# A change to a kernel

A Trainium2 kernel in raw Bass. Each change is traced through the code before it is run; then its result is given, and at the end why.

## The inputs

From the reference program:

~~~python
D_MODEL = 1024
BATCH = 1
SEQ = 512
DEPTH = 1
D_MIX = D_MODEL
GLA_HEADS = 4
GLA_DV = D_MIX // 2 // GLA_HEADS
GLA_DK = GLA_DV // 2
GLA_LOWRANK = 16
GLA_TAU = 16.0
GLA_CHUNK = 64
SWA_HEADS = 8
SWA_KV_HEADS = 2
SWA_HD = (D_MIX - GLA_HEADS * GLA_DV) // SWA_HEADS
SWA_WINDOW = 128
D_FF = 2816
CONV_K = 3
EPS = 1e-6
GLA_Q = GLA_HEADS * GLA_DK
GLA_K = GLA_HEADS * GLA_DK
GLA_V = GLA_HEADS * GLA_DV
GLA_R = GLA_HEADS * GLA_DV
SWA_Q = SWA_HEADS * SWA_HD
SWA_K = SWA_KV_HEADS * SWA_HD
SWA_V = SWA_KV_HEADS * SWA_HD
SPLITS = (GLA_Q, GLA_K, GLA_V, GLA_R, GLA_LOWRANK, SWA_Q, SWA_K, SWA_V)
P_IN = sum(SPLITS)
DEPTH_2 = 2
N_MIXERS = 3
HEAD_DIM = 64
BLOCK = 128
D_FF_2 = 4 * D_MODEL
A_HEADS = D_MODEL // HEAD_DIM
A_GROUPS = ((128, 1, 6), (512, 4, 5), (2048, 16, 5))
B_HEADS = D_MODEL // (2 * HEAD_DIM)
C_HEADS = D_MODEL // HEAD_DIM
C_KV_HEADS = 4
C_GROUP = C_HEADS // C_KV_HEADS
GRID_W = 64
ROPE_THETA = 10000.0
AXIS_ROPE_DIM = HEAD_DIM // 2
def setup_inputs(seed=0):
    out = dict(first_inputs(seed))
    for name, value in second_inputs(seed + 1).items():
        if name != "x":
            out[name + "_2"] = value
    return out
def setup_inputs(seed=0):
    import zlib
    import numpy as np
    out = dict(_drawn_inputs(seed))
    spreads = {}
    factors = {'mix_norm': 3.506,
     'b_alpha': 3.941,
     'gla_norm': 7.061,
     'q_norm': 8.0,
     'k_norm': 8.0,
     'sinks': 17.351,
     'ffn_norm': 4.826,
     'conv_b': 4.433,
     'norm_mix_g_2': 5.208,
     'norm_final_g_2': 8.303,
     'b_lambda_2': 4.96,
     'b_subln_g_2': 64.0,
     'norm_mlp_g_2': 8.0}
    for name, (base, spread) in spreads.items():
        noise = np.random.default_rng([zlib.crc32(name.encode()), seed]).standard_normal(out[name].shape)
        drawn = base * np.exp(spread * noise) if base else spread * noise
        out[name] = __import__('jax').numpy.asarray(drawn.astype(out[name].dtype))
    for name, factor in factors.items():
        out[name] = (out[name] * factor).astype(out[name].dtype)
    return out
~~~

## The kernel

This version passes the check below. Parts that the changes do not touch are left out, as marked.

~~~python
import math
from contextlib import ExitStack
import numpy as np
import concourse.bass as bass
from concourse import mybir
F32 = mybir.dt.float32
F32R = mybir.dt.float32r
ALU = mybir.AluOpType
ACT = mybir.ActivationFunctionType
P = 128
S = 512
D = 1024
KD = D // P
NQ = S // P
# ... lines 15 to 20 left out
PAIRS = 8
NEAR = 3
DIL = 4
CHUNK = 64
NCH = S // CHUNK
GH = 4
# ... lines 27 to 30 left out
N_IN = 18
# ... lines 32 to 34 left out
T_IN = 0
T_OUT = T_IN + N_IN
T_MLP1 = T_OUT + N_OUT
T_QKV = [0, 0]
T_WO = [0, 0]
T_MLP2 = [0, 0]
T_DOWN1 = T_MLP1 + N_UP1
_t = T_DOWN1 + N_DOWN1
for _l in range(2):
    T_QKV[_l] = _t
    T_WO[_l] = _t + 3 * PAIRS
    T_MLP2[_l] = T_WO[_l] + KD
    _t = T_MLP2[_l] + 2 * NF2
# ... lines 48 to 59 stand in the diff
IN_AT = {z: t for t, z in enumerate(IN_ORDER)}
SWN_TILES = [Z_SK, Z_SQ, Z_SQ + 1, Z_SQ + 2, Z_SQ + 3]
SWA_AT = 4
TURNS = [Z_SV, "kd0", "kd1", Z_GV, Z_GV + 1, Z_GV + 2, Z_GV + 3]
# ... lines 64 to 77 left out
for _name, _w in [("ident", P), ("flip", P), ("mean_d", P), ("mean_128", P), ("mean_64", P), ("gla_mask", P), ("reset", S)]:
    _ccols[_name] = (_n, _n + _w)
# ... lines 80 to 86 stand in the diff
        def sem(name):
            return ctx.enter_context(nc.semaphore(name))
        lse15 = sb("lse15", [P, 2, NQ, 15])
        small = sb("small", [P, 128])
        grp = sb("grp", [P, 6, NQ, 3])
# ... lines 92 to 96 left out
        xn_hi = sb("xn_hi", [P, KD, S], F32R)
# ... lines 98 to 101 left out
        with nc.sbuf_tensor("ff_space", [P, 2 * KD, S], F32) as early_space:
            with nc.sbuf_tensor("z", [P, N_IN, S], F32) as z, nc.sbuf_tensor("qkv", [P, 2, 3, S], F32) as qkv, \
                    nc.sbuf_tensor("prob", [P, 2, 2, S], F32) as prob, \
                    nc.sbuf_tensor("v_tok", [P, 2, 2, NQ, P], F32) as v_tok:
# ... lines 106 to 109 left out
        tmp = sb("tmp", [P, 4, S])
# ... lines 111 to 118 left out
        ff_hi, ff_lo, zr = arena[:, 0:KD], arena[:, KD:2 * KD], arena[:, 2 * KD:2 * KD + N_IN]
# ... lines 120 to 123 left out
        oT = z[:, 0:KD, :]
        pT = z[:, KD:2 * KD, :].rearrange("p (h k) s -> p h k s", h=2)
        banks = [ctx.enter_context(nc.psum_tensor(f"bank{i}", [P, S], F32)) for i in range(8)]
        G = banks[0:2]
        SC = banks[2:4]
        TR = banks[4:6]
        OB = banks[6]
        MB = banks[7]
        UP = banks[0:4]
        def pcol(name, a=0, b=None):
            s, e = _cols[name]
            return par[:, s + a:(e if b is None else s + b)]
        def ccol(name):
            s, e = _ccols[name]
            return con[:, s:e]
# ... lines 139 to 147 left out
        tile_done = sem("tile_done")
        evac = [sem(f"evac{i}") for i in range(2)]
        x_in_done = [sem(f"x_in{i}") for i in range(len(X_PARTS))]
        const_ready, acc_zero = sem("const_ready"), sem("acc_zero")
        sq_ready, acc_done, ss_done = sem("sq_ready"), sem("acc_done"), sem("ss_done")
# ... lines 153 to 171 left out
        up_done, up_scaled, down_done = sem("up_done"), sem("up_scaled"), sem("down_done")
        out_half = sem("out_half")
# ... lines 174 to 184 stand in the diff
        qk_high, qk_low = sem("qk_high"), sem("qk_low")
        pt_low, v_high = sem("pt_low"), sem("v_high")
# ... lines 187 to 212 left out
        def near(p):
            return p < NEAR
# ... lines 215 to 233 left out
        swa_v = v_tok[:, 0, 0]
        swn_y, swn_a, swn_b = (small[:, a:a + 8] for a in (24, 32, 40))
        neg_sinks = small[:, 56:64]
        acc = tmp[:, 2]
# ... lines 238 to 254 stand in the diff
            def load(m, p_, first=False):
                if not first:
                    sp.wait_ge(lo_ready, 2 * m + p_ - 1)
                if isinstance(m, int):
                    src = weights[2 * m + p_]
                else:
                    src = weights[bass.ds(2 * m + p_, 1)].rearrange("o p c -> (o p) c")
                sp.dma_start(stage[:, p_].rearrange("p k c -> p (k c)"), src).then_inc(stage_full[p_], 16)
            def loads(t0, t1):
                with sp.Fori(t0 // 2, t1 // 2) as m:
                    for p_ in range(2):
                        load(m, p_)
# ... lines 267 to 294 left out
            sp.dma_start(bucket, buckets).then_inc(buckets_in, 16)
# ... lines 296 to 302 left out
            sp.wait_ge(tables_saved, 48)
            sp.wait_ge(swa.maxed, 8 * 4)
            for l, core in enumerate((dil, dif)):
                if l == 1:
# ... lines 307 to 322 stand in the diff
            sp.wait_ge(out_sent, 16 * KD)
        @block.gpsimd
        def _(pool):
            def split_lo(m, p_):
                pool.wait_ge(hi_ready, 2 * m + p_ + 1)
                pool.wait_ge(tile_done, 2 * m + p_ - 1)
# ... lines 329 to 343 left out
            def split_t(t):
                split_lo((T_QKV[1] + t) // 2, t % 2)
# ... lines 346 to 373 left out
        def _(pe):
            skip = [0]
# ... lines 376 to 420 left out
            def tiles(t0, t1, hi, lo, nk=KD, ready=None, n=None):
                if ready is not None:
                    tile(t0 // 2, 0, hi, lo, nk, ready)
                    if n is not None:
                        norm(n)
                    tile(t0 // 2, 1, hi, lo, nk)
                    t0 += 2
                with pe.Fori(t0 // 2, t1 // 2) as m:
                    for p_ in range(2):
                        tile(m, p_, hi, lo, nk)
# ... lines 431 to 761 left out
            def segment(T, t, a, b):
                for j in range(a // 24, (b + 23) // 24):
                    dense(T, t + j, max(a - 24 * j, 0), min(b - 24 * j, 24))
            def layer_a():
                c, T = dil, T_QKV[0]
                E = T // 2 - skip[0]
                def run(p, a, b):
                    segment(T, 3 * p + 2, a, b)
# ... lines 770 to 782 left out
                def score_far(p):
                    projected(p, 1)
                    pe.wait_ge(c.maxed, 8 * p)
                    for n in range(NQ):
                        cols = slice(n * P, (n + 1) * P)
# ... lines 788 to 791 left out
                def turn_p(p, n):
# ... lines 793 to 800 left out
                def turn_far(p):
                    pe.wait_ge(c.copied, far_steps(p))
                    for h in range(2):
                        pe.wait_ge(c.scaled, far_steps(p) + h + 1)
                        for n in range(NQ):
                            mm = pe.transpose(TR[h][:, n * P:(n + 1) * P], far_prob[:, p % 2, h, n], ccol("flip"))
                        mm.then_inc(c.turned, 1)
                def turn_v(p):
                    projected(p, 2)
                    if p:
                        pe.wait_ge(c.v_ready, p)
                    for n in range(NQ):
                        mm = pe.transpose(MB[:, n * P:(n + 1) * P], qkv[:, p % 2, 2, n * P:(n + 1) * P], ident)
                    mm.then_inc(c.vt_done, 1)
                def value(p):
                    pe.wait_ge(c.copied, 8 * (p + 1) if near(p) else far_steps(p + 1))
                    pe.wait_ge(c.v_ready, p + 1)
                    if p:
                        pe.wait_ge(c.o_read, p)
                    for n in range(NQ):
                        a, b = c.ranges(p, n) if near(p) else (n, n + 1)
                        cols = slice(n * P, (n + 1) * P)
# ... lines 823 to 834 stand in the diff
                run(0, 0, 18)
                score(0, 0)
# ... lines 837 to 846 left out
                for p in range(1, NEAR):
                    score(p, 0)
                    run(p, 0, 18)
                    turn_p(p - 1, 3)
# ... lines 851 to 938 stand in the diff
                def run(p, a, b):
                    segment(T, 3 * p + 2, a, b)
                def score(p, n):
                    u = p % 2
                    if 4 * p + n >= 2:
                        pe.wait_ge(c.maxed, 8 * p + 2 * n - 2)
# ... lines 945 to 953 left out
                def turn_p(p, n):
# ... lines 955 to 962 left out
                def turn_v(p):
                    t = 3 * p + 4 if p < PAIRS - 1 else B_V
                    pe.wait_ge(evac[t % 2], E + t // 2 + 1)
                    if p:
                        pe.wait_ge(post_t, p)
                    for n in range(NQ):
                        mm = pe.transpose(OB[:, n * P:(n + 1) * P], qkv[:, p % 2, 2, n * P:(n + 1) * P], ident)
                    mm.then_inc(c.vt_done, 1)
                def value(p):
                    pe.wait_ge(pt_low, 4 * p + 4)
                    pe.wait_ge(c.v_ready, p + 1)
                    for i, (va, pa) in enumerate(((0, 0), (1, 0), (0, 1))):
                        for k in range(NQ):
                            mm = pe.matmul(OB[:], v_split[:, p % 2, va, k], pT_split[:, pa, k], start=(i == 0 and k == 0),
                                           stop=(i == 2 and k == NQ - 1))
                    mm.then_inc(c.o_done, 1)
# ... lines 979 to 988 left out
                def out_first(d):
                    out_part(T + 3 * PAIRS, E + 12, d, 0)
# ... lines 991 to 1023 left out
                pe.wait_ge(post_lo, PAIRS + 4)
# ... lines 1025 to 1028 left out
                value(p - 1)
                dense(T, B_V, 22, 24)
                turn_p(p, 0)
                out_first(0)
# ... lines 1033 to 1040 stand in the diff
                turn_p(p, 3)
                out_first(4)
                value(p)
                out_first(5)
# ... lines 1045 to 1047 left out
                pe.wait_ge(post_lo, 2 * PAIRS - 1)
                out_part(T + 3 * PAIRS, E + 12, 0, 1, [4, 5, 6])
                out_part(T + 3 * PAIRS, E + 12, 1, 1, [4, 5, 6])
                pe.wait_ge(post_lo, 2 * PAIRS)
# ... lines 1052 to 1072 left out
        def _(act):
            skip = [0]
# ... lines 1075 to 1090 left out
            def splits_x(t0, name):
# ... lines 1092 to 1285 left out
            with act.Fori(0, NF1 // 2) as i:
                for j in range(2):
# ... lines 1288 to 1298 left out
                    act.activation(f1_hi[:, bass.ds(2 * i + j, 1)].rearrange("p o s -> p (o s)"), UP[2 * j][:],
                                   ACT.Copy).then_inc(ffh_ready, 1)
            load_exp_and_ln()
            n_split = 2
            for d in range(KD):
# ... lines 1304 to 1307 left out
                act.wait_ge(evac[d % 2], T_MLP1 // 2 + WO_HALVES + d // 2 + 1)
                act.activation(xn_hi[:, d], x[:, d], ACT.Copy, scale=pcol("mix2a", d, d + 1)).then_inc(xh_ready, 1)
                act.activation(tmp[:, d % 2], x[:, d], ACT.Square).then_inc(sq_ready, 1)
# ... lines 1311 to 1316 stand in the diff
                def exp_both(p, n):
                    a, b = c.ranges(p, n)
# ... lines 1319 to 1324 left out
                def exp_far(p):
                    for n in range(NQ):
                        if n % 2 == 0:
                            act.wait_ge(c.negated, 4 * NEAR + 2 * (p - NEAR) + n // 2 + 1)
                        for h in range(2):
                            s, pr = 2 * n + h, far_prob[:, p % 2, h, n]
                            act.activation(pr, pr, ACT.Exp, bias=lse_nm[:, p, s:s + 1],
                                           accum_out=lse_sm[:, p, s:s + 1]).then_inc(c.expd, 1)
                def copy_p(p, n):
                    a, b = c.ranges(p, n)
                    for h in range(2):
                        act.wait_ge(c.turned, 8 * p + 2 * n + h + 1)
                        if n == 0 and h == 0 and p:
                            act.wait_ge(c.o_done, p)
# ... lines 1339 to 1348 stand in the diff
                        copy_p(p - 1, 2)
                    split_t(3 * p + 3)
                    exp_both(p, 0)
                    split_t(3 * p + 4)
                    if p:
                        copy_p(p - 1, 3)
                    exp_both(p, 1)
                    copy_p(p, 0)
                    exp_both(p, 2)
# ... lines 1358 to 1404 stand in the diff
                root(4)
                def split_t(t):
                    split_hi((T + t) // 2, t % 2)
                def qk_split_high(p, j):
                    t = (3 * p - 1 + j) if p else j
                    act.wait_ge(evac[t % 2], E + t // 2 + 1)
                    act.activation(qk_split[:, p % 2, j, 0], qkv[:, p % 2, j], ACT.Copy).then_inc(qk_high, 1)
                def v_split_high(p):
                    act.wait_ge(c.vt_done, p + 1)
                    if p >= 2:
                        act.wait_ge(c.o_done, p - 1)
                    act.activation(v_split[:, p % 2, 0], OB[:].rearrange("p (t f) -> p t f", t=NQ), ACT.Copy).then_inc(v_high, 1)
# ... lines 1417 to 1423 left out
                def copy_p(p, n):
                    act.wait_ge(c.turned, 4 * p + n + 1)
                    if n == 0 and p:
                        act.wait_ge(c.o_done, p)
                    act.activation(pT_split[:, 0, :, n * P:(n + 1) * P], TR[0][:].rearrange("p (k s) -> p k s", k=NQ),
                                   ACT.Copy).then_inc(c.copied, 1)
# ... lines 1430 to 1445 left out
                for p in range(PAIRS):
# ... lines 1447 to 1456 left out
                    copy_p(p, 0)
                    if p < PAIRS - 1:
# ... lines 1459 to 1468 stand in the diff
                    if p:
                        head_high(p - 1)
# ... lines 1471 to 1511 left out
        def _(dve):
# ... lines 1513 to 1531 left out
            def add_tiles_x(t0, n, name):
# ... lines 1533 to 1611 left out
            def project(t):
                dve.wait_ge(tile_done, t + 1)
                dve.tensor_tensor(z[:, IN_ORDER[t]], G[t % 2][:], rstd[:], ALU.mult).then_inc(evac[t % 2], 1)
# ... lines 1615 to 1641 left out
            def token_major(i):
                dve.wait_ge(turned_in, i + 1)
                dst = (swa_v, kd_tok[0], kd_tok[1], *(gv_tok[:, h] for h in range(GH)))[i]
# ... lines 1645 to 1666 left out
            def gating(i):
                dve.wait_ge(gla_t, i + 1)
                dlink(dve.tensor_tensor(gla_x[i], gla_x[i], z[:, Z_GR + i], ALU.mult))
                dve.wait_ge(sig_done, i + 1)
                dve.tensor_tensor(gla_x[i], gla_x[i], gla_sig[i], ALU.mult).then_inc(gla_x_ready, 1)
            def gla_low(i):
                dve.wait_ge(gla_hi, i + 1)
                dve.tensor_tensor(ff_lo[:, HEAD_AT[i]], gla_x[i], ff_hi[:, HEAD_AT[i]].bitcast(F32), ALU.subtract).then_inc(gla_lo, 1)
            def pair_low(p):
                dve.wait_ge(swa_hi, p + 1)
                dve.tensor_tensor(ff_lo[:, PAIR_AT[p]], OB[:], ff_hi[:, PAIR_AT[p]].bitcast(F32), ALU.subtract).then_inc(swa_lo, 1)
            def add_half(T, d, half):
                s = 4 * half + d // 2 + 1
# ... lines 1680 to 1686 stand in the diff
                dve.wait_ge(acc_zero, n)
                for d in range(KD + 1):
                    if d < KD:
                        add_half(T, d, 1)
                    if d:
                        dve.wait_ge(sq_ready, n * KD + d)
                        dve.wait_ge(acc_done, n * KD + d - 1)
                        dve.tensor_tensor(acc, acc, tmp[:, (d - 1) % 2], ALU.add).then_inc(acc_done, 1)
                    if d < KD:
                        dve.wait_ge(xh_ready, n * KD + d + 1)
                        dve.scalar_tensor_tensor(out=xn_lo[:, d], in0=x[:, d], scalar=pcol(name, d, d + 1),
                                                 in1=xn_hi[:, d].bitcast(F32), op0=ALU.mult, op1=ALU.subtract).then_inc(xn_ready, 1)
# ... lines 1699 to 1842 left out
            def layer_a():
                c, T = dil, T_QKV[0]
                dve.wait_ge(rstd_ready, 3)
                def project(p, j):
# ... lines 1847 to 1851 left out
                    if j == 0:
                        dst = dst[:, :, ::-1]
                    dve.scalar_tensor_tensor(out=dst, in0=src, scalar=(0.125 if j == 0 else 1.0), in1=rs, op0=ALU.mult,
                                             op1=ALU.mult).then_inc(evac[t % 2], 1)
                def v_copy(p):
                    dve.wait_ge(c.vt_done, p + 1)
                    dve.tensor_copy(v_tok[:, p % 2, 0], MB[:].rearrange("p (t f) -> p t f", t=NQ)).then_inc(c.v_ready, 1)
                def o_copy(p):
                    dve.wait_ge(c.o_done, p + 1)
                    if near(p):
                        dve.tensor_copy(oT[:, p], OB[:]).then_inc(c.o_read, 1)
                    else:
                        dve.tensor_copy(oT[:, p].rearrange("p (s n) -> p n s", n=NQ),
                                        OB[:].rearrange("p (n s) -> p n s", n=NQ)).then_inc(c.o_read, 1)
# ... lines 1866 to 1881 left out
                def maximum_far(p):
# ... lines 1883 to 1903 left out
                def scale_far(p):
# ... lines 1905 to 1907 left out
                    dve.wait_ge(c.recd, 4 * NEAR + p - NEAR + 1)
# ... lines 1909 to 1912 left out
                def low(p):
                    dve.wait_ge(gate_hi, p + 1)
                    dve.tensor_tensor(ff_lo[:, p], tmp[:, p % 2], ff_hi[:, p].bitcast(F32), ALU.subtract).then_inc(post_lo, 1)
                def gating(p):
                    i = sum(p >= first for first in GATES) - 1
# ... lines 1918 to 1924 stand in the diff
                for p in range(NEAR):
                    if p:
# ... lines 1927 to 1936 left out
                    if p:
                        o_copy(p - 1)
# ... lines 1939 to 1963 stand in the diff
                dlink(dve.tensor_tensor(own.rearrange("p n (q h) -> p n q h", h=2), own.rearrange("p n (q h) -> p n q h", h=2),
                                        lse_nm[:, 0:NEAR].rearrange("p q (n h) -> p n q h", h=2), ALU.subtract))
# ... lines 1966 to 1990 stand in the diff
                dlink(dve.tensor_tensor(far_lse, far_lse, lse_nm[:, NEAR:PAIRS].rearrange("p q (n h) -> p n q h", h=2),
                                        ALU.subtract))
                dve.tensor_reduce(m3, each, mybir.AxisListType.X, ALU.max).then_inc(grp_d, 1)
# ... lines 1994 to 2000 stand in the diff
                dve.wait_ge(grp_d, 8)
                dve.tensor_reduce(s3, grp[:, 2], mybir.AxisListType.X, ALU.add).then_inc(grp_d, 1)
                dve.wait_ge(grp_d, 9)
                dve.reciprocal(s3, s3).then_inc(grp_d, 1)
                dve.wait_ge(grp_d, 10)
# ... lines 2006 to 2029 stand in the diff
                def project(p, j):
                    t = (4 + 3 * p if p < PAIRS - 1 else B_V) if j == 2 else (3 * p - 1 + j if p else j)
                    dve.wait_ge(tile_done, T + t + 1)
                    dst = qkv[:, p % 2, j].rearrange("p (n s) -> p n s", n=NQ)
                    src, rs = G[t % 2][:].rearrange("p (n s) -> p n s", n=NQ), rstd[:].rearrange("p (n s) -> p n s", n=NQ)
                    if j == 0:
                        dst = dst[:, :, ::-1]
                    dve.scalar_tensor_tensor(out=dst, in0=src, scalar=(0.125 if j == 0 else 1.0), in1=rs, op0=ALU.mult,
                                             op1=ALU.mult).then_inc(evac[t % 2], 1)
# ... lines 2039 to 2065 left out
                def turned_low(p, n):
                    dve.wait_ge(c.copied, 4 * p + n + 1)
                    cols = slice(n * P, (n + 1) * P)
                    dve.tensor_tensor(pT_split[:, 1, :, cols], TR[0][:].rearrange("p (k s) -> p k s", k=NQ),
                                      pT_split[:, 0, :, cols].bitcast(F32), ALU.subtract).then_inc(pt_low, 1)
# ... lines 2071 to 2086 left out
                    dve.tensor_tensor(qk_split[:, 0, j, 1], qkv[:, 0, j], qk_split[:, 0, j, 0].bitcast(F32),
                                      ALU.subtract).then_inc(qk_low, 1)
                last = PAIRS - 1
# ... lines 2090 to 2097 stand in the diff
                    combine(p, 0)
                    combine(p, 1)
                    if p < last:
                        project(p + 1, 0)
                    else:
                        project(p, 2)
                    turned_low(p, 0)
# ... lines 2105 to 2116 stand in the diff
                    if p == last:
                        add_out(2, 0)
                    turned_low(p, 2)
# ... lines 2120 to 2179 left out
    return np.concatenate([one_hot(every), masks(every), one_hot(own), masks(own)], axis=1).astype(np.float32)
# ... lines 2181 to 2201 left out
def _tiles(w):
    k, n = w.shape
    return w.reshape(k // P, P, n // P, P).transpose(2, 1, 0, 3).reshape(n // P, P, (k // P) * P)
def _halves(w):
    return _tiles(w).reshape(KD // 2, 2, P, 2, D // 2).transpose(3, 0, 2, 1, 4).reshape(KD, P, D)
def _weights(i):
# ... lines 2208 to 2211 left out
    seq = [_tiles(np.concatenate([sk, sv, heads, gq, gk, gv, gr], axis=1))[IN_ORDER]]
    wo = i["w_out"][0]
    low = wo[512:].reshape(8, 64, D)[[0, 4, 1, 5, 2, 6, 3, 7]].reshape(512, D)
    seq.append(_halves(np.concatenate([low[:384], wo[:512], low[384:]])))
    up = i["w_up"][0].reshape(D, 2, NF1, P).transpose(0, 2, 1, 3).reshape(D, 2 * FF1)
    seq.append(_tiles(up))
    down = _tiles(i["w_down"][0]).reshape(KD, P, NF1, P).transpose(0, 2, 1, 3)
    seq.append(down.reshape(N_DOWN1, KD, P, P).transpose(0, 2, 1, 3).reshape(N_DOWN1, P, D))
# ... lines 2220 to 2226 stand in the diff
        up, down = _tiles(i["mlp_w_in_2"][l]), i["mlp_w_out_2"][l]
        for n in range(NF2 // KD):
            seq += [up[KD * n:KD * n + KD], _tiles(down[D * n:D * n + D])]
    return np.concatenate(seq)
def _params(i):
# ... lines 2232 to 2235 left out
    def cols(v):
# ... lines 2237 to 2257 left out
def kernel(**inputs):
    import concourse.bacc as bacc
    from concourse.bass_utils import run_bass_kernel_spmd
    i = {k: np.asarray(v) for k, v in inputs.items()}
    arrays = {
# ... lines 2263 to 2269 stand in the diff
    }
    nc = bacc.Bacc("TRN2", target_bir_lowering=False, num_devices=1)
    args = [nc.dram_tensor(n, a.shape, F32, kind="ExternalInput").ap() for n, a in arrays.items()]
    tables = [nc.dram_tensor(f"table{l}", (16, w), F32, kind="Internal").ap() for l, w in enumerate((1024, 1024, 256))]
# ... lines 2274 to 2277 left out
~~~

## The check

Each version is built for the chip and then run in the instruction-level simulator with its race detector on. The run must end, and the outputs must be finite and agree with the reference within bounds. A version can fail by a data race, a semaphore race, a deadlock, NaN or inf, wrong values, a read of memory that it has not written, or a refusal by the build. The simulator fills memory that was never written with NaN and refuses most reads of bytes that still belong to an earlier tile.

## Change 1, to the kernel above

~~~diff
--- before.py
+++ after.py
@@ -48,12 +48,12 @@
 N_TILES = _t
 WO_HALVES = KD // 2
 EVAC_SKIP = (N_UP1 + N_DOWN1) // 2 - KD // 2 - WO_HALVES
-MLP2_SKIP = (EVAC_SKIP, EVAC_SKIP - WO_HALVES)
+MLP2_SKIP = (EVAC_SKIP - WO_HALVES, EVAC_SKIP - 2 * WO_HALVES)
 B_V = 3 * PAIRS - 1
-A_ORDER = ([(0, 0), (0, 1)] + [t for p in range(NEAR + 2) for t in ((p + 1, 0), (p + 1, 1), (p, 2))] +
-           [(6, 0), (6, 1), (7, 0), (7, 1), (5, 2), (6, 2), (7, 2)])
+FAR_AT = 3 * NEAR + 2
+A_ORDER = ([(0, 0), (0, 1)] + [t for p in range(NEAR) for t in ((p + 1, 0), (p + 1, 1), (p, 2))] +
+           [(p, j) for p in range(NEAR + 1, PAIRS) for j in range(2)] + [(p, 2) for p in range(NEAR, PAIRS)])
 A_AT = {t: i for i, t in enumerate(A_ORDER)}
-A_END = 3 * (NEAR + 2) + 2
 Z_SK, Z_SV, Z_SQ, Z_GQ, Z_GK, Z_GV, Z_GR = 0, 1, 2, 6, 8, 10, 14
 IN_ORDER = [Z_SK, Z_SV, Z_SQ, Z_GK, Z_GK + 1, Z_SQ + 1, Z_GV, Z_GV + 1, Z_GQ, Z_SQ + 2, Z_GQ + 1, Z_GV + 2, Z_GV + 3,
             Z_SQ + 3, Z_GR, Z_GR + 1, Z_GR + 2, Z_GR + 3]
@@ -80,7 +80,7 @@
     _n += _w
 N_CON = _n
 LAMBDA_INIT = 0.8 - 0.6 * math.exp(-0.3 * 1)
-def program(nc, x_in, params, consts, sel, buckets, swa_table, weights, tables, out):
+def program(nc, x_in, params, consts, buckets, swa_table, weights, tables, out):
     with ExitStack() as ctx:
         def sb(name, shape, dt=F32):
             return ctx.enter_context(nc.sbuf_tensor(name, shape, dt))
@@ -174,11 +174,11 @@
         tab_mm, tab_sb, tables_saved = sem("tab_mm"), sem("tab_sb"), sem("tables_saved")
         lam_sum, lam_exp = sem("lam_sum"), sem("lam_exp")
         grp_d, grp_a, grp_t, grp_row = sem("grp_d"), sem("grp_a"), sem("grp_t"), sem("grp_row")
+        gate_wide, gate_wide_act = sem("gate_wide"), sem("gate_wide_act")
         gate_mm, gated, gate_hi, post_ln = sem("gate_mm"), sem("gated"), sem("gate_hi"), sem("post_ln")
         post_sq, post_mm, post_t, post_hi, post_lo = (sem("post_sq"), sem("post_mm"), sem("post_t"),
                                                       sem("post_hi"), sem("post_lo"))
         scaled_out, final_ready, final_pool = sem("scaled_out"), sem("final_ready"), sem("final_pool")
-        sel_in = sem("sel_in")
         squared = sem("squared")
         xh_ready, xn_ready = sem("xh_ready"), sem("xn_ready")
         u_ready = sem("u_ready")
@@ -238,17 +238,26 @@
         eps_col = small[:, 96:97]
         decay = small[:, 0:16].rearrange("p (j c) -> p j c", j=2)
         lam_s, neg_lam = small[:, 16:20], small[:, 20:21]
-        selector = z[0:3, 16:18].rearrange("p a s -> p (a s)")
         near_row = tmp[0:1, 3]
         dif_bank = [SC, (TR[1], MB)]
-        GROUPS = [(0, 6), (6, 11), (11, 16)]
         GATES = [0, 3, 5, 6]
         gate_bank = [SC[0], SC[1], TR[0], TR[1]]
+        gate_tok = [z[:, 16], z[:, 17], prob[:, 0, 0], prob[:, 0, 1]]
+        gate_from = [(0, 0), (1, 1), (1, 2), (2, 2)]
         def toeplitz(table, p):
             w = table.shape[1]
             return bass.AP(tensor=table.tensor, offset=2 * p * w, ap=[[1, P], [w, 2], [1, EXT if w > EXT else P]])
         def far_steps(p):
             return 8 * NEAR + 2 * (p - NEAR)
+        def far_slot(p):
+            return (p - NEAR) % 4
+        def gate_parts(i):
+            a, b = gate_from[i]
+            dst = gate_tok[i].rearrange("p (n f) -> p n f", n=NQ)
+            if a == b:
+                return dst, grp[:, 5, :, a:a + 1].broadcast_to([P, NQ, P])
+            return (dst.rearrange("p n (h f) -> p n h f", h=2),
+                    grp[:, 5, :, a:b + 1].rearrange("p n (h o) -> p n h o", o=1).broadcast_to([P, NQ, 2, P // 2]))
         far_prob = prob[:].rearrange("p u h (n s) -> p u h n s", n=NQ)
         @block.sync
         def _(sp):
@@ -307,16 +316,17 @@
                     sp.wait_ge(dil.maxed, 8 * PAIRS)
                 for p in range(2):
                     bias_load(core, tables[l], p, p, None)
-                loads(T_QKV[l], T_QKV[l] + 6)
-                if l == 0:
-                    sp.wait_ge(tile_done, T_QKV[0] + 1)
-                    sp.dma_start(selector, sel).then_inc(sel_in, 16)
-                loads(T_QKV[l] + 6, T_QKV[l] + 8)
+                T = T_QKV[l]
+                loads(T, T + 8)
                 for p in range(1, PAIRS - 1):
                     bias_load(core, tables[l], p + 1, (p + 1) % 2, 8 * p)
-                    for t in range(T_QKV[l] + 3 * p + 5, T_QKV[l] + 3 * p + 8):
+                    a = 3 * p + 5 if l == 1 or p <= NEAR else 2 * p + 8
+                    for t in range(T + a, T + a + (3 if l == 1 or p < NEAR else 2)):
                         load(t // 2, t % 2)
-                loads(T_QKV[l] + 3 * PAIRS + 2, T_QKV[1] if l == 0 else N_TILES)
+                if l == 0:
+                    loads(T + 2 * PAIRS + 6, T_QKV[1])
+                else:
+                    loads(T + 3 * PAIRS + 2, N_TILES)
             for k in (0, 1, 2, 6, 3, 4, 5, 7):
                 sp.wait_ge(*((final_ready, k + 1) if k < OUT_DVE else (final_pool, k - OUT_DVE + 1)))
                 sp.dma_start(out[:, k], z[:, k]).then_inc(out_sent, 16)
@@ -823,12 +833,15 @@
                         for j in range(b - a):
                             for h in range(2):
                                 r = slice(64 * h, 64 * h + 64)
-                                mm = pe.matmul(OB[r, cols], v_tok[:, p % 2, 0, a + j, r], pT[:, h, j, cols], start=(j == 0),
+                                mm = pe.matmul(OB[r, cols], v_tok[:, p % 2, 0, a + j, r], pT[:, h, j if near(p) else far_slot(p), cols], start=(j == 0),
                                                stop=(j == b - a - 1))
                     mm.then_inc(c.o_done, 1)
                 def gate(i):
-                    pe.matmul(gate_bank[i][:], selector[:, GATES[i] * P:(GATES[i] + 1) * P], tmp[0:3, 3], start=True,
-                              stop=True).then_inc(gate_mm, 1)
+                    pe.wait_ge(*((gate_wide, i + 1) if i < 2 else (gate_wide_act, i - 1)))
+                    pe.wait_ge(*((c.maxed, 8 * PAIRS) if i < 2 else (c.copied, far_steps(PAIRS))))
+                    for n in range(NQ):
+                        mm = pe.transpose(gate_bank[i][:, n * P:(n + 1) * P], gate_tok[i][:, n * P:(n + 1) * P], ccol("flip"))
+                    mm.then_inc(gate_mm, 1)
                 tile(T // 2, 0, xn_hi, xn_lo, ready=(xn_ready, KD * 2, KD))
                 norm(2)
                 tile(T // 2, 1, xn_hi, xn_lo)
@@ -851,88 +864,89 @@
                     turn_v(p - 1)
                     score(p, 1)
                     run(p, 18, 36)
+                    turn_p(p, 0)
                     value(p - 1)
-                    turn_p(p, 0)
                     score(p, 2)
                     run(p, 36, 54)
                     turn_p(p, 1)
                     score(p, 3)
                     run(p, 54, 72)
                     turn_p(p, 2)
-                p = NEAR
-                run(p, 0, 18)
-                turn_p(p - 1, 3)
-                turn_v(p - 1)
-                score_far(p)
-                run(p, 18, 38)
-                value(p - 1)
-                run(p, 38, 60)
-                score_far(p + 1)
-                run(p, 60, 72)
-                p = NEAR + 1
-                turn_far(p - 1)
-                run(p, 0, 16)
-                turn_v(p - 1)
-                run(p, 16, 28)
-                value(p - 1)
-                run(p, 28, 44)
-                turn_far(p)
-                run(p, 44, 60)
-                score_far(p + 1)
-                run(p, 60, 72)
-                p = NEAR + 2
-                run(p, 0, 16)
-                turn_v(p - 1)
-                run(p, 16, 28)
-                value(p - 1)
-                run(p, 28, 44)
-                turn_far(p)
-                run(p, 44, 60)
-                score_far(p + 1)
-                run(p, 60, 66)
+                def far(a, b):
+                    segment(T, FAR_AT, a, b)
+                def out_first(d):
+                    out_part(T_WO[0], E + 12, d, 0)
+                far(0, 18)
+                turn_p(2, 3)
+                turn_v(2)
+                score_far(3)
+                far(18, 38)
+                value(2)
+                far(38, 60)
+                score_far(4)
+                far(60, 74)
+                turn_far(3)
+                far(74, 98)
                 pe.wait_ge(grp_d, 4)
-                pe.wait_ge(c.copied, far_steps(p + 1))
+                pe.wait_ge(c.copied, far_steps(4))
                 for n in range(NQ):
                     mm = pe.transpose(TR[0][0:1, n * P:(n + 1) * P], grp[:, 1, n, 0:1], ccol("flip"))
                 mm.then_inc(grp_t, 1)
-                run(p, 66, 78)
+                far(98, 106)
+                score_far(5)
+                far(106, 116)
                 pe.wait_ge(grp_row, 1)
+                turn_far(4)
+                far(116, 138)
+                pe.wait_ge(c.copied, far_steps(5))
                 for n in range(NQ):
                     mm = pe.matmul(TR[1][:, n:n + 1], near_row[:, n * P:(n + 1) * P], ident[0:1, 0:1], start=True, stop=True)
                 mm.then_inc(grp_t, 1)
-                run(p, 78, 106)
-                score_far(p + 2)
-                run(p, 106, 128)
-                turn_v(p)
-                run(p, 128, 138)
-                value(p)
+                far(138, 154)
+                score_far(6)
+                far(154, 162)
                 pe.wait_ge(grp_d, 5)
-                turn_far(p + 1)
-                run(p, 138, 152)
-                turn_v(p + 1)
-                run(p, 152, 161)
-                value(p + 1)
-                run(p, 161, 164)
-                pe.wait_ge(grp_d, 11)
-                pe.wait_ge(c.v_ready, PAIRS - 1)
-                for n in range(NQ):
-                    mm = pe.transpose(MB[0:3, n * P:(n + 1) * P], grp[:, 5, n, :], ccol("flip"))
-                mm.then_inc(grp_t, 1)
-                run(p, 164, 168)
-                turn_far(p + 2)
-                pe.wait_ge(grp_row, 2)
-                pe.wait_ge(sel_in, 16)
+                turn_far(5)
+                far(162, 202)
+                score_far(7)
+                far(202, 208)
+                turn_far(6)
+                far(208, 226)
+                turn_v(3)
+                far(226, 236)
+                value(3)
+                far(236, 248)
+                turn_v(4)
+                far(248, 254)
+                turn_far(7)
+                far(254, 262)
+                value(4)
+                far(262, 272)
+                turn_v(5)
                 gate(0)
-                turn_v(p + 2)
                 gate(1)
-                value(p + 2)
+                far(272, 284)
+                value(5)
+                far(284, 296)
+                turn_v(6)
                 gate(2)
                 gate(3)
-                for k in range(PAIRS):
+                far(296, 308)
+                value(6)
+                far(308, 312)
+                for k in range(4):
                     pe.wait_ge(post_lo, k + 1)
-                    for t in (T_WO[0], T_WO[0] + 1):
-                        part(t, ff_hi, ff_lo, [k], first=(k == 0), last=(k == PAIRS - 1))
-                tiles(T_WO[0] + 2, T_MLP2[0], ff_hi, ff_lo)
+                    for d in range(2):
+                        out_part(T_WO[0], E + 12, d, 0, [k])
+                turn_v(7)
+                out_first(2)
+                value(7)
+                for d in range(3, KD):
+                    out_first(d)
+                pe.wait_ge(post_lo, PAIRS)
+                for d in range(KD):
+                    out_part(T_WO[0], E + 12, d, 1)
+                skip[0] -= WO_HALVES
             def layer_b():
                 c, T = dif, T_QKV[1]
                 E = T // 2 - skip[0]
@@ -1033,8 +1047,9 @@
                 scores(p, 2)
                 turn_p(p, 1)
                 out_first(1)
+                out_part(T + 3 * PAIRS, E + 12, 2, 0, [0, 1])
                 head_norm(p - 1)
-                out_first(2)
+                out_part(T + 3 * PAIRS, E + 12, 2, 0, [2, 3])
                 turn_p(p, 2)
                 turn_v(p)
                 out_first(3)
@@ -1311,6 +1326,7 @@
             skip[0] = EVAC_SKIP
             def layer_a():
                 c, T = dil, T_QKV[0]
+                E = T // 2 - skip[0]
                 root(2)
                 def split_t(t):
                     split_hi((T + t) // 2, t % 2)
@@ -1339,10 +1355,10 @@
                         act.activation(pT[:, h, 0:b - a, n * P:(n + 1) * P],
                                        TR[h][:, 0:(b - a) * P].rearrange("p (k s) -> p k s", k=b - a), ACT.Copy).then_inc(c.copied, 1)
                 def copy_far(p):
-                    act.wait_ge(c.o_done, p)
+                    act.wait_ge(c.o_done, NEAR if p < PAIRS - 1 else NEAR + 1)
                     for h in range(2):
                         act.wait_ge(c.turned, far_steps(p) + h + 1)
-                        act.activation(pT[:, h, 0], TR[h][:], ACT.Copy).then_inc(c.copied, 1)
+                        act.activation(pT[:, h, far_slot(p)], TR[h][:], ACT.Copy).then_inc(c.copied, 1)
                 split_t(2)
                 for p in range(NEAR):
                     if p:
@@ -1358,47 +1374,70 @@
                     split_t(3 * p + 5)
                     copy_p(p, 1)
                     exp_both(p, 3)
-                p = NEAR
-                copy_p(p - 1, 2)
-                split_t(3 * p + 3)
-                split_t(3 * p + 4)
-                copy_p(p - 1, 3)
-                exp_far(p)
-                split_t(3 * p + 5)
-                for p in (NEAR + 1, NEAR + 2):
-                    split_t(3 * p + 3)
-                    if p == NEAR + 1:
-                        copy_far(p - 1)
-                    exp_far(p)
-                    split_t(3 * p + 4)
-                    copy_far(p)
-                    split_t(3 * p + 5)
+                def gate_high(p):
+                    act.wait_ge(gated, p + 1)
+                    act.activation(ff_hi[:, p], tmp[:, p % 2], ACT.Copy).then_inc(gate_hi, 1)
+                copy_p(2, 2)
+                split_t(12)
+                split_t(13)
+                copy_p(2, 3)
+                exp_far(3)
                 act.wait_ge(c.scaled, 8 * NEAR)
                 act.activation(lhe[:, 0].rearrange("p n (q h) -> p n q h", h=2),
                                lse_sm[:, 0:NEAR].rearrange("p q (n h) -> p n q h", h=2), ACT.Ln).then_inc(grp_a, 1)
+                split_t(14)
+                split_t(15)
+                copy_far(3)
                 act.wait_ge(grp_d, 2)
                 act.activation(lhe[:, 1], lhe[:, 1], ACT.Exp).then_inc(grp_a, 1)
+                exp_far(4)
                 act.wait_ge(grp_d, 3)
                 act.activation(grp[:, 1, :, 0:1], grp[:, 1, :, 0:1], ACT.Ln).then_inc(grp_a, 1)
-                split_t(3 * p + 6)
-                exp_far(p + 1)
-                split_t(3 * p + 7)
-                split_t(3 * p + 8)
-                exp_far(p + 2)
-                split_t(3 * p + 9)
-                copy_far(p + 1)
+                split_t(16)
+                split_t(17)
+                copy_far(4)
+                exp_far(5)
+                split_t(18)
+                split_t(19)
+                copy_far(5)
+                exp_far(6)
+                split_t(20)
+                split_t(21)
+                copy_far(6)
+                exp_far(7)
                 act.wait_ge(c.expd, 8 * PAIRS)
                 act.wait_ge(grp_d, 5)
                 act.activation(lse15[:, 0, :, 5:15].rearrange("p n (q h) -> p n q h", h=2),
                                lse_sm[:, NEAR:PAIRS].rearrange("p q (n h) -> p n q h", h=2), ACT.Ln).then_inc(grp_a, 1)
+                split_t(22)
                 act.wait_ge(grp_d, 7)
                 act.activation(lse15[:, 1], lse15[:, 1], ACT.Exp).then_inc(grp_a, 1)
-                split_t(3 * p + 10)
-                copy_far(p + 2)
-                for p in range(PAIRS):
-                    act.wait_ge(gated, p + 1)
-                    act.activation(ff_hi[:, p], tmp[:, p % 2], ACT.Copy).then_inc(gate_hi, 1)
-                splits_x(T_WO[0], "mlp2a")
+                split_t(23)
+                copy_far(7)
+                act.wait_ge(grp_d, 11)
+                for i in (2, 3):
+                    act.activation(*gate_parts(i), ACT.Copy).then_inc(gate_wide_act, 1)
+                gate_high(0)
+                gate_high(1)
+                split_t(24)
+                gate_high(2)
+                gate_high(3)
+                split_t(25)
+                gate_high(4)
+                gate_high(5)
+                split_t(26)
+                gate_high(6)
+                gate_high(7)
+                split_t(27)
+                split_t(28)
+                split_t(29)
+                for d in range(KD):
+                    if d % 2:
+                        split_t(30 + d // 2)
+                    act.wait_ge(evac[d % 2], E + 12 + WO_HALVES + d // 2 + 1)
+                    act.activation(xn_hi[:, d], x[:, d], ACT.Copy, scale=pcol("mlp2a", d, d + 1)).then_inc(xh_ready, 1)
+                    act.activation(tmp[:, d % 2], x[:, d], ACT.Square).then_inc(sq_ready, 1)
+                skip[0] -= WO_HALVES
             def layer_b():
                 c, T = dif, T_QKV[1]
                 E = T // 2 - skip[0]
@@ -1459,10 +1498,12 @@
                         qk_split_high(p + 1, 0)
                     exp_both(p, 2)
                     copy_p(p, 1)
+                    if p == 0:
+                        qk_split_high(1, 1)
                     exp_both(p, 3)
                     if p:
                         head_root(p - 1)
-                    if p < PAIRS - 1:
+                    if 0 < p < PAIRS - 1:
                         qk_split_high(p + 1, 1)
                     split_t(3 * p + 5)
                     copy_p(p, 2)
@@ -1680,7 +1721,7 @@
                 if d % 2:
                     dve.wait_ge(tile_done, T + s)
                 else:
-                    dve.wait_ge(out_half, s if T == T_OUT else s + KD)
+                    dve.wait_ge(out_half, s + KD * (T_OUT, T_WO[0], T_WO[1]).index(T))
                 dve.tensor_tensor(x[:, d], x[:, d], G[d % 2][:], ALU.add).then_inc(evac[d % 2], 1)
             def add_second(T, n, name):
                 dve.memset(acc, 0.0).then_inc(acc_zero, 1)
@@ -1918,7 +1959,11 @@
                     dve.wait_ge(gate_mm, i + 1)
                     if p >= 2:
                         dve.wait_ge(post_lo, p - 1)
-                    dve.tensor_tensor(tmp[:, p % 2], oT[:, p], gate_bank[i][:], ALU.mult).then_inc(gated, 1)
+                    dve.tensor_tensor(tmp[:, p % 2].rearrange("p (s n) -> p n s", n=NQ), oT[:, p].rearrange("p (s n) -> p n s", n=NQ),
+                                      gate_bank[i][:].rearrange("p (n s) -> p n s", n=NQ), ALU.mult).then_inc(gated, 1)
+                def spread_gate(i):
+                    dst, src = gate_parts(i)
+                    dve.tensor_copy(dst, src).then_inc(gate_wide, 1)
                 dve.memset(lse15[:, 0], NEG)
                 project(0, 0)
                 project(0, 1)
@@ -1939,25 +1984,14 @@
                     project(p + 1, 1)
                     scale(p, 2)
                     maximum(p, 3)
-                p = NEAR
-                scale(p - 1, 3)
-                project(p - 1, 2)
-                v_copy(p - 1)
-                maximum_far(p)
-                project(p + 1, 0)
-                o_copy(p - 1)
-                project(p + 1, 1)
-                scale_far(p)
-                maximum_far(p + 1)
-                for p in (NEAR + 1, NEAR + 2):
-                    project(p - 1, 2)
-                    v_copy(p - 1)
-                    project(p + 1, 0)
-                    o_copy(p - 1)
-                    scale_far(p)
-                    project(p + 1, 1)
-                    if p == NEAR + 1:
-                        maximum_far(p + 1)
+                scale(2, 3)
+                project(2, 2)
+                v_copy(2)
+                maximum_far(3)
+                project(4, 0)
+                o_copy(2)
+                project(4, 1)
+                scale_far(3)
                 own, e6 = lhe[:, 0], lhe[:, 1]
                 top, total = grp[:, 0, :, 0:1], grp[:, 1, :, 0:1]
                 dve.wait_ge(grp_a, 1)
@@ -1966,25 +2000,31 @@
                 dve.tensor_reduce(top.rearrange("p n o -> p (n o)"), own, mybir.AxisListType.X, ALU.max).then_inc(grp_d, 1)
                 dve.wait_ge(grp_d, 1)
                 dve.tensor_tensor(e6, own, top.broadcast_to([P, NQ, 6]), ALU.subtract).then_inc(grp_d, 1)
+                maximum_far(4)
+                project(5, 0)
                 dve.wait_ge(grp_a, 2)
                 dve.tensor_reduce(total.rearrange("p n o -> p (n o)"), e6, mybir.AxisListType.X, ALU.add).then_inc(grp_d, 1)
+                scale_far(4)
                 dve.wait_ge(grp_a, 3)
                 dve.scalar_tensor_tensor(out=total, in0=total, scalar=math.log(5 / 6), in1=top, op0=ALU.add,
                                          op1=ALU.add).then_inc(grp_d, 1)
-                maximum_far(p + 1)
-                project(p + 2, 0)
+                project(5, 1)
                 dve.wait_ge(grp_t, 1)
                 dve.tensor_copy(near_row.rearrange("p (n s) -> p n s", n=NQ)[:, :, ::-1],
                                 TR[0][0:1].rearrange("p (s n) -> p n s", n=NQ)).then_inc(grp_row, 1)
+                maximum_far(5)
+                project(6, 0)
+                scale_far(5)
                 dve.wait_ge(grp_t, 2)
                 dve.tensor_copy(lse15[:, 0, :, 4], TR[1][:, 0:NQ]).then_inc(grp_d, 1)
-                project(p + 2, 1)
-                scale_far(p + 1)
-                maximum_far(p + 2)
-                project(p, 2)
-                v_copy(p)
-                o_copy(p)
-                project(p + 1, 2)
+                project(6, 1)
+                maximum_far(6)
+                project(7, 0)
+                scale_far(6)
+                project(7, 1)
+                maximum_far(7)
+                project(3, 2)
+                v_copy(3)
                 each, e15, m3, s3 = lse15[:, 0], lse15[:, 1], small[:, 88:92], small[:, 92:96]
                 far_lse = each[:, :, 5:15].rearrange("p n (q h) -> p n q h", h=2)
                 dve.wait_ge(grp_a, 4)
@@ -1994,7 +2034,9 @@
                 dve.wait_ge(grp_d, 6)
                 dve.tensor_tensor(e15, each, m3.rearrange("p (n o) -> p n o", o=1).broadcast_to([P, NQ, 15]),
                                   ALU.subtract).then_inc(grp_d, 1)
-                v_copy(p + 1)
+                scale_far(7)
+                o_copy(3)
+                project(4, 2)
                 dve.wait_ge(grp_a, 5)
                 dve.tensor_reduce(grp[:, 2], e15.rearrange("p n (g h) -> p n g h", h=5), mybir.AxisListType.X,
                                   ALU.add).then_inc(grp_d, 1)
@@ -2006,24 +2048,43 @@
                 dve.scalar_tensor_tensor(out=grp[:, 5], in0=grp[:, 2], scalar=3.0,
                                          in1=s3.rearrange("p (n o) -> p n o", o=1).broadcast_to([P, NQ, 3]),
                                          op0=ALU.mult, op1=ALU.mult).then_inc(grp_d, 1)
-                dve.wait_ge(grp_t, 3)
-                dve.tensor_copy(tmp[0:3, 3].rearrange("p (s n) -> p n s", n=NQ),
-                                MB[0:3].rearrange("p (n s) -> p n s", n=NQ)).then_inc(grp_row, 1)
-                scale_far(p + 2)
-                project(p + 2, 2)
-                o_copy(p + 1)
+                v_copy(4)
+                dve.wait_ge(grp_d, 11)
+                spread_gate(0)
+                spread_gate(1)
+                o_copy(4)
+                project(5, 2)
+                v_copy(5)
                 gating(0)
-                v_copy(p + 2)
                 gating(1)
                 low(0)
+                o_copy(5)
+                low(1)
                 gating(2)
-                low(1)
-                o_copy(p + 2)
-                for p in range(3, PAIRS):
-                    gating(p)
-                    low(p - 1)
-                low(PAIRS - 1)
-                add_tiles_x(T_WO[0], 3, "mlp2a")
+                project(6, 2)
+                gating(3)
+                v_copy(6)
+                low(2)
+                low(3)
+                o_copy(6)
+                project(7, 2)
+                gating(4)
+                gating(5)
+                add_half(T_WO[0], 0, 0)
+                add_half(T_WO[0], 1, 0)
+                low(4)
+                v_copy(7)
+                low(5)
+                gating(6)
+                add_half(T_WO[0], 2, 0)
+                o_copy(7)
+                gating(7)
+                low(6)
+                add_half(T_WO[0], 3, 0)
+                low(7)
+                for d in range(4, KD):
+                    add_half(T_WO[0], d, 0)
+                add_second(T_WO[0], 3, "mlp2a")
             def layer_b():
                 c, T = dif, T_QKV[1]
                 dve.wait_ge(rstd_ready, 5)
@@ -2090,8 +2151,11 @@
                 for p in range(PAIRS):
                     if p:
                         project(p - 1, 2)
+                    if p > 1:
                         turned_low(p - 1, 3)
                     maximum(p, 0)
+                    if p == 1:
+                        turned_low(0, 3)
                     maximum(p, 1)
                     if p:
                         v_split_low(p - 1)
@@ -2105,12 +2169,14 @@
                     if p == last:
                         add_out(0, 0)
                     maximum(p, 2)
+                    if p == 0:
+                        project(1, 1)
                     maximum(p, 3)
                     turned_low(p, 1)
                     combine(p, 2)
-                    if p < last:
+                    if 0 < p < last:
                         project(p + 1, 1)
-                    else:
+                    elif p == last:
                         head_out(p - 1)
                         add_out(1, 0)
                     combine(p, 3)
@@ -2220,7 +2286,7 @@
     for l, (qkv, wo) in enumerate((("a_w_qkv_2", "a_w_o_2"), ("b_w_qkv_2", "b_w_o_2"))):
         w = i[qkv][0].reshape(D, 3, PAIRS, P).transpose(0, 2, 1, 3).reshape(D, 3 * D)
         if l == 0:
-            seq += [_tiles(w)[[3 * p + j for p, j in A_ORDER]], _tiles(i[wo][0])]
+            seq += [_tiles(w)[[3 * p + j for p, j in A_ORDER]], _halves(i[wo][0])]
         else:
             order = [0, 1] + [3 * q + j for p in range(PAIRS - 1) for q, j in ((p + 1, 0), (p + 1, 1), (p, 2))] + [B_V]
             seq += [_tiles(w)[order], _halves(i[wo][0])]
@@ -2263,7 +2329,6 @@
         "x_in": np.ascontiguousarray(i["x"][0].reshape(S, KD, P).transpose(2, 1, 0)),
         "params": _params(i),
         "consts": _constants(),
-        "sel": (np.repeat([0] * 6 + [1] * 5 + [2] * 5, 64)[None] == np.arange(3)[:, None]).astype(np.float32),
         "buckets": _buckets(),
         "swa_table": _swa_table(),
         "weights": _weights(i),
~~~

### Trace

1. Hunks in order.
- `A_ORDER`, `FAR_AT`, `MLP2_SKIP`: tile order and evacuation offsets.
- `sel`, `sel_in`, `selector`: removed from signature, semaphores, load and arrays. `gate_wide` and `gate_wide_act` added.
- `gate_tok` (z 16, z 17, two quarters of `prob`), `gate_parts`, `far_slot`.
- Sync: load order of layer a.
- PE: `value` slots, `gate` as transposes into SC and TR, the far schedule, half tiles of `T_WO[0]`. Layer b: `out_part` of d 2 cut in two.
- ACT: `copy_far` waits and slots, far schedule, `gate_high`, the x splits. Layer b: `qk_split_high(1, 1)` earlier.
- DVE: `add_half` index, `gating` layout, `spread_gate`, far schedule; layer b order for pairs 0 and 1.
- Weights: `_halves` for the first output projection.

2. Tile order. 2 + 9 = 11 tiles precede the far ones, so `FAR_AT = 11` agrees. Then (4,0)..(7,1) are 11..18 and (3,2)..(7,2) are 19..23, 24 in all. 13 far tiles of 24 units make 312, where `far(308, 312)` ends. DVE projects (4,0), (4,1), (5,0), (5,1), (6,0), (6,1), (7,0), (7,1), (3,2), (4,2) and on: the same order, banks alternating.

3. Loads. p=1: 8–10; p=2: 11–13; p=3: 14, 15; p=4: 16, 17; p=5: 18, 19; p=6: 20, 21; then `T + 2 * PAIRS + 6` = T+22. There is no gap. Tiles 20 and 21 follow a wait for `maxed` 48, which is `maximum_far(5)`, well before ACT's `split_t(20)`. This closes.

4. Do `pT` slots collide? Pairs 3, 4, 5, 6 take slots 0..3 and pair 7 takes slot 0. `copy_far` waits for `o_done` 3 (value(2) done) and, for pair 7, 4 (value(3) done). Slot 0 is then free. Closed.

5. Can far probabilities be overwritten before they are turned? `maximum_far(5)` reuses pair 3's half and stands after DVE's `grp_t` 1, which PE raises after `turn_far(3)`. `maximum_far(6)` stands after `grp_t` 2, after `turn_far(4)`. `maximum_far(7)` consumes `score_far(7)`, behind `turn_far(5)` on PE. The Trainium skill's TensorE page says matmuls complete in program order, so these hold as long as `maximum_far` waits for its scores (its body is left out).

6. TR sharing with the group values. The `grp_t` 1 transposes wait for `copied` 26 (`copy_far(3)`), and `turn_far(4)` waits for `grp_row` 1. The `grp_t` 2 products wait for `copied` 28, and `turn_far(5)` waits for `grp_d` 5, raised by the DVE copy out of TR[1]. Clean.

7. Is there a cycle? At `grp_d` 4 PE has finished tile 14. DVE needs `score_far(4)`, tile 13 and `grp_a` 2 and 3; ACT needs splits 14 and 15 (tiles up to 13), `turn_far(3)` and `grp_d` 2 and 3. All are behind PE's position. At `turn_v(4)` DVE must reach `project(4, 2)`: it needs `grp_a` 4, `scale_far(7)` and value(3), all earlier. At value(4) `v_copy(4)` needs `grp_a` 5, after split 22, after tile 20, finished at unit 240. At `turn_v(6)` DVE passes `low(0)` and `low(1)`, needing `gate_high` after `copy_far(7)`, which needs `turn_far(7)`, issued at 254. No cycle appears in the printed lines.

8. Gates. `gate_tok` 0 and 1 are written by `spread_gate` after `dve.wait_ge(grp_d, 11)`. Entries 2 and 3 lie in prob half 0, last held by pair 6; ACT writes them after `copy_far(7)`, whose `turned` wait follows `turn_far(6)`. SC is free at `maxed` 64, TR at `copied` 34. The group pairs (0,0), (1,1), (1,2), (2,2) match heads 6/5/5. The transposes leave columns in (n s) order, and `gating` views tmp and oT as `(s n) -> n s`. Values agree.

9. `v_tok` and OB. `v_copy(5)` writes half 1 after `o_copy(3)` saw value(3) done. Value(p) waits for `o_read` p. Closed.

10. Is every `oT[:, p]` written by `o_copy(p)` ordered before `gating(p)` reads it on the same engine? `gating` is visible whole: `dve.wait_ge(gate_mm, i + 1)`, then `if p >= 2: dve.wait_ge(post_lo, p - 1)`, then the product. Pair 5: `o_copy(5)`, then `gating(2)`, then `low(2)` waits for `gate_hi` 3, which ACT raises only after `gating(2)`; `gating(5)` is later still. Pair 6: `o_copy(6)`, `gating(4)`, then `low(4)` waits for `gate_hi` 5; `gating(6)` follows. Both round trips pass through ACT.

11. Pair 7: the new lines are `o_copy(7)` and, directly after, `gating(7)`. The latter waits for `gate_mm` 4, raised by PE's `gate(3)` before value(6). It also waits for `post_lo` 6, raised by `low(5)`, which DVE issued before `gating(6)`, `add_half(T_WO[0], 2, 0)` and `o_copy(7)`. Both counts can be met without `o_copy(7)` having finished. `o_copy` increments `c.o_read` to 8, but nothing on DVE waits for 8. So a copy into `oT[:, 7]` and the read of those bytes by the next DVE instruction have no semaphore between them.

12. Does the queue close it? The Trainium skill's VectorE page states that the DRAIN does not make a same-engine read-after-write safe, and measures a consecutive op reading the tail of the previous output stale. The kernel itself waits on DVE's own counts in such places: `dve.wait_ge(grp_d, 9)` before the in-place reciprocal, `dve.wait_ge(acc_done, ...)`, `dlink(...)` in `gating(i)`, and the new `grp_d` 11. Formerly `o_copy(7)` came before `gating(3)`, and later `low` waits on `gate_hi` covered pair 7. That cover is gone. The suspicion stands.

13. Output half tiles. PE runs k 0..3 for d 0 and 1 with `post_lo` 1..4, before `turn_v(7)`. DVE has issued `low(3)` and `project(7, 2)` before `add_half(T_WO[0], 0, 0)`, so that runs. ACT's split 27 follows `gate_high(7)`, and only d 6 and 7 need it; `gating(7)` does not wait on them. The `add_half` offset gives 0, 8, 16 for the three projections. `tmp` is reused by ACT squares only after second-half evacuations, past `low(7)`.

14. Layer b. `project(1, 1)` (tile 3) still follows `project(1, 0)` (tile 2), and ACT's high split waits on its evacuation. The score and combine bodies are left out; the printed moves show no fault.

15. Weighing: schedule, banks and gate layout hold as far as printed. The one fault is the unordered write and read of `oT[:, 7]` by adjacent DVE instructions, present on every schedule. The forecast is a data race at `gating(7)`.

Verdict before the run: it fails with a data race (chance of passing: 17 in 100).

### Result

The version failed with a data race.

~~~text
RaceCondition: Single-core race (core 0)
READ(z) without proper synchronization with prior op WRITE(z) which is DVE instruction #893, but this READ is only synchronized with DVE instructions through #890.
Prior Instruction I-10243 : DVE TensorCopy wait:S[dil_o]>=8 out=[dt.float32@z_set+3584:[[9216, 128], [1, 4], [4, 128]]] in=[dt.float32@bank6_set:[[512, 128], [1, 512]]]  update:S[dil_oread]++1
Current Instruction I-10246 : DVE TensorTensor wait:S[post_lo]>=6 out=[dt.float32@tmp_set+512:[[2048, 128], [1, 4], [4, 128]]] in=[dt.float32@z_set+3584:[[9216, 128], [1, 4], [4, 128]], dt.float32@bank5_set:[[512, 128], [1, 512]]] op=AluOpType.mult  update:S[gated]++1
~~~

## Trying a fix

Step 11 of the trace found this fault. The prior instruction, #893, is `o_copy(7)`, raising `dil_oread`; the current one is `gating(7)`, whose `post_lo` 6 comes from `low(5)`, #890. The repair supplies a DVE wait for `c.o_read` 8 between them.

~~~diff
--- before.py
+++ after.py
@@ -2079,4 +2079,5 @@
                 add_half(T_WO[0], 2, 0)
                 o_copy(7)
+                dve.wait_ge(c.o_read, PAIRS)
                 gating(7)
                 low(6)
~~~

Each of the eight `o_copy` calls raises `c.o_read` once, so `PAIRS` is reached only when `o_copy(7)` has finished, and the product then reads settled bytes. That copy needs only `value(7)`, which does not depend on `gating(7)`, so the wait adds no cycle. Pairs 5 and 6 keep their round trips through ACT. The remaining risk is a second fault in the half tiles after it or in the reordered layer b, parts of which are left out. Chance of passing: 77 in 100.

The patched version passed the check.

The run confirms that the wait for `c.o_read` 8 ends the race and that no second fault shows in the half tiles or layer b; the patched version was not run on a chip. The patch cures the fault and leaves the order of change 1 as it was. Another place, not run: `o_copy(7)` before `gating(6)`, with `low(6)` before `gating(7)`.

## Why change 1 failed

The deciding rule is on the Trainium skill's VectorE page and agrees with the message: DRAIN does not make a same-engine read-after-write safe.

Before change 1, `low(3)` protected pair 7: it waited for `gate_hi` 4, which follows `gating(3)`, well before `gating(7)`.

Chip harm is unclear: the page measured stale reads of a tail and of `[P,1]` scalars, whereas here the same elements are read in the order written.

The trace in hindsight. The forecast before the run of change 1 was right. Steps 11 and 12 decided it and hold: one found that no count on DVE covers the copy, the other named the lost cover.

Step 5 rested on the left-out body of `maximum_far`, and step 14 on left-out score and combine bodies. The pass of the patched version shows, for the simulator only, no fault in what steps 4 to 9, 13 and 14 examine, and the patch leaves those lines unchanged.

To carry over. When a schedule change moves a VectorE producer closer to its VectorE reader, find which instruction supplies each semaphore count that VectorE waits for between the two. Check that at least one of these counts needs the producer to have finished (it comes from the producer, from a later VectorE compute instruction, or from another engine after a wait on either), or that an explicit drain stands between the two. Queue order alone does not order the bytes.
